# A change to a kernel

A Trainium2 kernel in raw Bass. Each change is traced through the code before it is run; then its result is given, and at the end why.

## The inputs

From the reference program:

~~~python
D_MODEL = 1024
BATCH = 1
SEQ = 512
DEPTH = 2
GRID_W = 64
CTX_LEN = 256
N_Q_HEADS = 8
N_KV_HEADS = 2
Q_PER_KV = N_Q_HEADS // N_KV_HEADS
HEAD_DIM = 64
WINDOW = 128
ATTN_BLOCK = WINDOW
ROPE_THETA = 10000.0
FNET_GROUPS = 4
FNET_GROUP_DIM = 128
ATTN_WIDTH = N_Q_HEADS * HEAD_DIM
KV_WIDTH = N_KV_HEADS * HEAD_DIM
FNET_WIDTH = FNET_GROUPS * FNET_GROUP_DIM
AB_IN_WIDTH = ATTN_WIDTH + 2 * KV_WIDTH + FNET_WIDTH
AB_OUT_WIDTH = ATTN_WIDTH + FNET_WIDTH
SGU_GROUPS = 8
SGU_GROUP_DIM = 128
SGU_WIDTH = SGU_GROUPS * SGU_GROUP_DIM
SGU_CHUNK = 128
PEER_HEADS = 8
PEER_NKEYS = 128
PEER_TOPK = 16
PEER_KEY_DIM = 256
PEER_EXPERTS = PEER_NKEYS * PEER_NKEYS
PEER_BLOCK = 128
N_MOD = 6
N_EVEN = (DEPTH + 1) // 2
N_ODD = DEPTH // 2
RMS_EPS = 1e-6
NEG_INF = -1e30
kernel_name = "hybrid_dit_swa_fnet_sgu_peer"
_drawn_inputs = setup_inputs
def setup_inputs(seed: int = 0) -> dict:
    key = jax.random.key(seed)
    ks = jax.random.split(key, 21)
    D = D_MODEL
    def nrm(k, shape, s):
        return jax.random.normal(k, shape, jnp.float32) * s
    return {
        "x": nrm(ks[0], (BATCH, SEQ, D), 1.0),
        "c": nrm(ks[1], (BATCH, D), 1.0),
        "ctx": nrm(ks[2], (BATCH, CTX_LEN, D), 1.0),
        "c_ctx": nrm(ks[3], (D,), 1.0),
        "ada_w": nrm(ks[4], (DEPTH, D, N_MOD * D), 0.3 * D ** -0.5),
        "ada_b": nrm(ks[5], (DEPTH, N_MOD * D), 0.02),
        "norm_mix_w": 1.0 + nrm(ks[6], (DEPTH, D), 0.02),
        "norm_ffn_w": 1.0 + nrm(ks[7], (DEPTH, D), 0.02),
        "ab_w_in": nrm(ks[8], (N_EVEN, D, AB_IN_WIDTH), D ** -0.5),
        "ab_w_out": nrm(ks[9], (N_EVEN, AB_OUT_WIDTH, D), AB_OUT_WIDTH ** -0.5),
        "attn_sink": nrm(ks[10], (N_EVEN, N_Q_HEADS), 0.5),
        "gs_w_in": nrm(ks[11], (N_ODD, D, 2 * SGU_WIDTH), D ** -0.5),
        "gs_norm_w": 1.0 + nrm(ks[12], (N_ODD, SGU_WIDTH), 0.02),
        "gs_w_s": nrm(ks[13], (N_ODD, SGU_GROUPS, SGU_CHUNK, SGU_CHUNK), SGU_CHUNK ** -0.5),
        "gs_b_s": 1.0 + nrm(ks[14], (N_ODD, SGU_GROUPS, SGU_CHUNK), 0.1),
        "gs_w_out": nrm(ks[15], (N_ODD, SGU_WIDTH, D), SGU_WIDTH ** -0.5),
        "peer_w_q": nrm(ks[16], (DEPTH, D, PEER_HEADS * PEER_KEY_DIM), D ** -0.5),
        "peer_keys": nrm(ks[17], (DEPTH, PEER_HEADS, 2, PEER_NKEYS, PEER_KEY_DIM // 2), (PEER_KEY_DIM // 2) ** -0.5),
        "peer_u": nrm(ks[18], (DEPTH, PEER_EXPERTS, D), D ** -0.5),
        "peer_v": nrm(ks[19], (DEPTH, PEER_EXPERTS, D), 1.0),
        "norm_out_w": 1.0 + nrm(ks[20], (D,), 0.02),
    }
def setup_inputs(seed=0):
    import zlib
    import numpy as np
    out = dict(_drawn_inputs(seed))
    spreads = {}
    factors = {'ctx': 3.51,
     'c_ctx': 2.764,
     'norm_mix_w': 5.601,
     'attn_sink': 8.0,
     'gs_norm_w': 8.0,
     'gs_b_s': 3.606,
     'norm_out_w': 2.95}
    for name, (base, spread) in spreads.items():
        noise = np.random.default_rng([zlib.crc32(name.encode()), seed]).standard_normal(out[name].shape)
        drawn = base * np.exp(spread * noise) if base else spread * noise
        out[name] = __import__('jax').numpy.asarray(drawn.astype(out[name].dtype))
    for name, factor in factors.items():
        out[name] = (out[name] * factor).astype(out[name].dtype)
    return out
~~~

## The kernel

This version passes the check below. Parts that the changes do not touch are left out, as marked.

~~~python
from contextlib import ExitStack
import numpy as np
import concourse.bass as bass
from concourse import mybir
F32 = mybir.dt.float32
F32R = mybir.dt.float32r
BF16 = mybir.dt.bfloat16
U32 = mybir.dt.uint32
ALU = mybir.AluOpType
ACT = mybir.ActivationFunctionType
AX = mybir.AxisListType
P = 128
D = 1024
KD = D // P
SEQ = 512
NB = SEQ // P
CTX = 256
NCB = CTX // P
DEPTH = 2
N_MOD = 6
HEADS, KV_HEADS, HEAD_DIM = 8, 2, 64
Q_PER_KV = HEADS // KV_HEADS
SCALE = HEAD_DIM ** -0.5
# ... lines 24 to 27 left out
PH, NKEYS, TOPK = 8, 128, 16
HS = 2 * PH
HK = PH * TOPK
TG = 8
FETCHED = 2
# ... lines 33 to 39 left out
SH_M, SC_M, G_M, SH_F, SC_F, G_F = range(N_MOD)
ROW_C, ROW_CCTX, ROW_MIX, ROW_FFN, ROW_OUT, ROW_SGU = 0, 8, 16, 32, 48, 56
SMALL_ROWS = 64
ADA_ROWS = N_MOD * KD
class Lay:
    def __init__(self, nc, tag, at, size):
        self.nc, self.tag, self.at, self.end = nc, tag, at, at + size
    def sb(self, name, shape, dt=F32):
        size = mybir.dt.size(dt)
        for n in shape[1:]:
            size *= n
        got = self.nc.alloc_sbuf_tensor_at(f"{self.tag}_{name}", shape, dt, offset=self.at)
        self.at += -(-size // 32) * 32
        assert self.at <= self.end, (name, self.at, self.end)
        return got
class Room:
# ... lines 56 to 66 left out
    def sb(self, name, shape, dt=F32):
        return self.stack.enter_context(self.nc.sbuf_tensor(f"{self.tag}_{name}", shape, dt))
    def ps(self, name, shape, dt=F32):
        return self.stack.enter_context(self.nc.psum_tensor(f"{self.tag}_{name}", shape, dt))
    def sem(self, name):
        self.sems.append(self.nc.alloc_semaphore(f"{self.tag}_{name}"))
        return self.sems[-1]
# ... lines 74 to 82 left out
def three_passes(nc, out, w_hi, w_lo, x_hi, x_lo, first, last):
    nc.tensor.matmul(out, w_hi, x_hi, start=first, stop=False)
    nc.tensor.matmul(out, w_hi, x_lo, start=False, stop=False)
    return nc.tensor.matmul(out, w_lo, x_hi, start=False, stop=last)
class Modulations:
# ... lines 88 to 92 left out
        self.nc, self.tiles, self.ada = nc, t["ada_tiles"], ada
        self.cond = room.sb("cond", [P, KD, self.COL])
        self.pick = room.sb("pick", [P, 2])
        self.bias = room.sb("bias", [P, DEPTH * ADA_ROWS])
        self.raw = [room.sb(f"raw{j}", [P, KD, D]) for j in range(2)]
        self.flat = room.sb("flat", [P, D])
        self.bank = room.ps("bank", [P, 512])
        self.s_in = [room.sem(f"vector_in{j}") for j in range(2)]
        self.s_mm, self.s_flat, self.s_taken = (room.sem(n) for n in ("vector_mm", "vector_flat", "vector_taken"))
# ... lines 102 to 138 left out
    def take_vector(self, dve, v):
        dve.wait_ge(self.s_mm, self.STEPS * v + 3)
        at = slice(v * KD, (v + 1) * KD)
# ... lines 142 to 145 left out
def front_phase(nc, t, xT, small, ident, ones, eps, iota, hi, lo, ring, mods, kvcT, mixT, mod,
                split_at, mix_at):
    TILES, ROPED, KV = 6 + FG, 5, 4
    with Room(nc, "front") as r:
# ... lines 150 to 160 left out
        S = 4
        scaled = [r.sb(f"scaled{j}", [P, SEQ]) for j in range(S)]
        modded = [r.sb(f"modded{j}", [P, SEQ]) for j in range(S)]
        w_hi = [r.sb(f"w_hi{j}", [P, KD, P], F32R) for j in range(2)]
        w_lo = [r.sb(f"w_lo{j}", [P, KD, P], F32R) for j in range(2)]
        spun = [r.sb(f"spun{j}", [P, SEQ]) for j in range(2)]
        turned = r.ps("turned", [P, 512])
        bank = [r.ps(f"bank{j}", [P, 512]) for j in range(4)]
# ... lines 169 to 175 left out
        s_square, s_pair, s_sum, s_std, s_rstd, s_gain, s_low = (
            r.sem(x) for x in ("square", "pair", "sum", "std", "rstd", "gain", "low"))
# ... lines 178 to 180 left out
        s_hi, s_lo, s_mm, s_out, s_kv, s_kept = (
            r.sem(x) for x in ("w_hi", "w_lo", "multiplied", "taken", "kv", "kv_taken"))
# ... lines 183 to 214 left out
        def _(pe):
# ... lines 216 to 221 left out
            def total(square, ps, n, first):
# ... lines 223 to 267 left out
        def _(act):
# ... lines 269 to 272 left out
            def flatten(v):
                if v >= 1:
                    act.wait_ge(mods.s_mm, mods.STEPS * v)
                for h in range(2):
                    act.wait_ge(mods.s_mm, mods.STEPS * v + h + 1)
                    act.activation(mods.flat[:, h * 512:(h + 1) * 512], bank[2 * v + h][:, :],
                                   ACT.Copy).then_inc(mods.s_flat, 1)
            def split_hi(m):
                act.wait_ge(s_w[m % 2], 16 * (m // 2 + 1))
                if m >= 2:
                    act.wait_ge(s_mm, m - 1)
                act.activation(w_hi[m % 2][:, :, :], ring[m % 2][:, :, :], ACT.Copy).then_inc(s_hi, 1)
            def take(m):
                act.wait_ge(s_kv if KV <= m < KV + 2 else s_mm, m - KV + 1 if KV <= m < KV + 2 else m + 1)
                act.activation(mixT[:, m, :], out[m % 2][:, :], ACT.Copy).then_inc(s_out, 1)
            def context(k):
                act.wait_ge(s_c_scaled, k + 1)
                act.activation(c_hi[:, k, :], scaled[k % S][:, 0:CTX], ACT.Identity,
                               bias=mod(0, SH_M, 1)[:, k:k + 1]).then_inc(s_c_moved, 1)
# ... lines 292 to 294 left out
            act.wait_ge(s_sum, 1)
            act.activation(x_rstd[:, :], out[0][:, :], ACT.Sqrt, bias=eps[:, 0:1], scale=1.0 / D).then_inc(s_std, 1)
# ... lines 297 to 300 left out
            act.wait_ge(s_sum, 2)
            act.activation(c_rstd[:, :], out[1][:, 0:CTX], ACT.Sqrt, bias=eps[:, 0:1], scale=1.0 / D).then_inc(s_std, 1)
            flatten(1)
            split_hi(0)
            for k in range(KD):
# ... lines 306 to 309 left out
                act.activation(hi[:, k, :], scaled[k % S][:, :], ACT.Identity,
                               bias=mod(0, SH_M)[:, k:k + 1]).then_inc(s_x_moved, 1)
            split_hi(1)
            for m in range(TILES):
# ... lines 314 to 319 left out
                if KV <= m < KV + 2:
                    act.wait_ge(s_mm, m + 1)
                    act.activation(kvcT[:, m - KV, :], kv[m - KV], ACT.Copy).then_inc(s_kept, 1)
        @block.vector
        def _(dve):
            nc.vector.memset(mods.cond[:, :, :], 0.0).then_inc(s_clear, 1)
            nc.vector.memset(ones[:, :], 1.0).then_inc(s_set, 1)
            nc.vector.memset(eps[:, :], EPS).then_inc(s_set, 1)
            dve.wait_ge(s_turn, 1)
            nc.vector.tensor_copy(small[:, :], turned[:, 0:SMALL_ROWS]).then_inc(s_col, 1)
            nc.vector.tensor_copy(mods.bias[:, :], turned[:, P:P + 96]).then_inc(s_col, 1)
# ... lines 331 to 333 left out
            def pairs(square, first):
                for i in range(KD // 2):
                    dve.wait_ge(s_square, first + 2 * i + 2)
                    nc.vector.tensor_tensor(square[:, 2 * i, :], square[:, 2 * i, :], square[:, 2 * i + 1, :],
                                            ALU.add).then_inc(s_pair, 1)
            def split_lo(m):
                dve.wait_ge(s_hi, m + 1)
                nc.vector.tensor_tensor(w_lo[m % 2][:, :, :], ring[m % 2][:, :, :], f32(w_hi[m % 2][:, :, :]),
                                        ALU.subtract).then_inc(s_lo, 1)
# ... lines 343 to 351 left out
            nc.vector.tensor_scalar(x_gain[:, :], mod(0, SC_M), 1.0, None, ALU.add).then_inc(s_gain, 1)
            nc.vector.tensor_scalar(c_gain[:, :], mod(0, SC_M, 1), 1.0, None, ALU.add).then_inc(s_gain, 1)
            weight = small[:, ROW_MIX:ROW_MIX + KD]
            dve.wait_ge(s_gain, 2)
            nc.vector.tensor_tensor(x_gain[:, :], x_gain[:, :], weight, ALU.mult).then_inc(s_gain, 1)
            nc.vector.tensor_tensor(c_gain[:, :], c_gain[:, :], weight, ALU.mult).then_inc(s_gain, 1)
            dve.wait_ge(s_rstd, 2)
            dve.wait_ge(s_gain, 4)
            for k in range(KD):
                if k >= S:
                    dve.wait_ge(s_x_moved, k - S + 1)
                nc.vector.scalar_tensor_tensor(out=scaled[k % S][:, :], in0=xT[:, k, :], scalar=x_gain[:, k:k + 1],
                                               in1=x_rstd[:, :], op0=ALU.mult, op1=ALU.mult).then_inc(s_x_scaled, 1)
                if k == 1:
                    split_lo(0)
            def context(k):
# ... lines 368 to 371 left out
                nc.vector.scalar_tensor_tensor(out=scaled[k % S][:, 0:CTX], in0=ctxT[:, k, :],
                                               scalar=c_gain[:, k:k + 1], in1=c_rstd[:, :], op0=ALU.mult,
                                               op1=ALU.mult).then_inc(s_c_scaled, 1)
            def context_low(k):
                dve.wait_ge(s_c_moved, k + 1)
                nc.vector.scalar_tensor_tensor(out=c_lo[:, k, :], in0=scaled[k % S][:, 0:CTX],
                                               scalar=mod(0, SH_M, 1)[:, k:k + 1], in1=f32(c_hi[:, k, :]),
                                               op0=ALU.add, op1=ALU.subtract).then_inc(s_c_low, 1)
            def rope(m):
# ... lines 381 to 383 left out
                nc.vector.tensor_tensor(spun[m % 2][:, :], bank[m % 2][:, :], sin[:, :], ALU.mult).then_inc(s_sin, 1)
                nc.vector.tensor_tensor(mixT[:, m, :], mixT[:, m, :], cos[:, :], ALU.mult).then_inc(s_cos, 1)
                dve.wait_ge(s_sin, m + 1)
                dve.wait_ge(s_cos, m + 1)
                nc.vector.tensor_tensor(mixT[:, m, :], mixT[:, m, :], spun[m % 2][:, :], ALU.add).then_inc(s_add, 1)
            split_lo(1)
            context(0)
            context(1)
            for m in range(2, TILES):
# ... lines 393 to 398 left out
                split_lo(m)
# ... lines 400 to 402 left out
def final_phase(nc, src, weight, ones, eps, plain, out):
    with Room(nc, "nout") as r:
        square = r.sb("square", [P, KD, SEQ])
        rstd = r.sb("rstd", [P, SEQ])
        total = r.ps("total", [P, 512])
        s_sq, s_pair, s_sum, s_std, s_rstd, s_n = (r.sem(x) for x in ("sq", "pair", "sum", "std", "rstd", "normed"))
        s_out = r.sem("written")
        block = r.block()
        @block.sync
        def _(sp):
            for k in range(0, KD, 2):
                sp.wait_ge(s_n, k + 2)
                sp.dma_start(out[:, k:k + 2, :], plain[:, k:k + 2, :]).then_inc(s_out, 16)
            sp.wait_ge(s_out, 16 * KD // 2)
        @block.tensor
        def _(pe):
            for i in range(KD // 2):
                pe.wait_ge(s_pair, i + 1)
                mm = nc.tensor.matmul(total[:, :], ones[:, :], square[:, 2 * i, :],
                                      start=(i == 0), stop=(i == KD // 2 - 1))
            mm.then_inc(s_sum, 1)
        @block.scalar
        def _(act):
            for k in range(KD):
                act.activation(square[:, k, :], src[:, k, :], ACT.Square).then_inc(s_sq, 1)
            act.wait_ge(s_sum, 1)
            act.activation(rstd[:, :], total[:, :], ACT.Sqrt, bias=eps[:, 0:1], scale=1.0 / D).then_inc(s_std, 1)
        @block.vector
        def _(dve):
            for i in range(KD // 2):
                dve.wait_ge(s_sq, 2 * i + 2)
                nc.vector.tensor_tensor(square[:, 2 * i, :], square[:, 2 * i, :], square[:, 2 * i + 1, :],
                                        ALU.add).then_inc(s_pair, 1)
            dve.wait_ge(s_std, 1)
            nc.vector.reciprocal(rstd[:, :], rstd[:, :]).then_inc(s_rstd, 1)
            dve.wait_ge(s_rstd, 1)
# ... lines 439 to 445 stand in the diff
        gain = r.sb("gain", [P, KD])
        S = 4
        scaled = [r.sb(f"scaled{j}", [P, SEQ]) for j in range(S)]
# ... lines 449 to 468 stand in the diff
        def _(pool):
            for k in range(KD):
                pool.wait_ge(s_moved, k + 1)
                nc.gpsimd.tensor_tensor(lo[:, k, :], modded[k % S][:, :], f32(hi[:, k, :]),
# ... lines 473 to 500 stand in the diff
                act.wait_ge(s_in[j], q * 16 + 16)
                act.wait_ge(s_mm, q * 2 + j + 1)
# ... lines 503 to 515 stand in the diff
                    act.wait_ge(s_low, k - S + 1)
# ... lines 517 to 523 stand in the diff
            for j in range(2):
                take(tiles // 2 - 1, j)
# ... lines 526 to 553 stand in the diff
    with Room(nc, "attn") as r:
        mask = r.sb("mask", [P, 2, P])
        sink = r.sb("sink", [P, HEADS])
        v = r.sb("v", [P, NB + NCB, P])
        s_sb = [r.sb(f"scores{j}", [P, KEYS]) for j in range(2)]
        prob = [r.sb(f"prob{j}", [P, KEYS]) for j in range(2)]
        pT = [r.sb(f"probT{j}", [P, KEYS // P, Q_PER_KV, P]) for j in range(2)]
        stat = r.sb("stat", [P, 2, 8])
        ps_s = [r.ps(f"ps_s{j}", [P, 2, 512]) for j in range(2)]
        ps_t = r.ps("ps_t", [P, 2, 512])
        ps_o = r.ps("ps_o", [P, 512])
        names = ("in", "vt", "v", "s", "sc", "ctx", "mx", "nm", "exp", "den", "rec", "norm", "tr", "pt", "pv",
                 "ohi", "olo", "dft")
        q = {x: r.sem(x) for x in names}
        block = r.block()
        units = [(n, g, j) for n in range(NB) for j in range(Q_PER_KV) for g in range(KV_HEADS)]
# ... lines 570 to 574 left out
        def _(sp):
# ... lines 576 to 581 left out
            for v in range(mods.FIRST + 2, mods.COUNT):
                sp.wait_ge(mods.s_mm, mods.STEPS * (v - 2) + 2)
# ... lines 584 to 586 left out
        def _(pe):
            for b in range(NB + NCB):
                src = vT[:, b * P:(b + 1) * P] if b < NB else vcT[:, (b - NB) * P:(b - NB + 1) * P]
                mm = nc.tensor.transpose(ps_t[:, b // 4, (b % 4) * P:(b % 4 + 1) * P], src, ident[:, :])
# ... lines 591 to 604 left out
            def turn(u):
# ... lines 606 to 612 left out
                for b in range(blocks):
                    mm = nc.tensor.transpose(ps_t[:, b // 4, (b % 4) * P:(b % 4 + 1) * P],
                                             prob[u % 2][:, b * P:(b + 1) * P], ident[:, :])
# ... lines 616 to 653 left out
        def _(act):
# ... lines 655 to 660 left out
            def exponentials(u):
# ... lines 662 to 668 left out
                act.activation(prob[u % 2][:, 0:c + CTX], s_sb[u % 2][:, 0:c + CTX], ACT.Exp, bias=st[:, 1:2],
                               scale=SCALE, accum_out=st[:, 2:3]).then_inc(q["exp"], 1)
                act.activation(st[:, 3:4], sink[:, h:h + 1], ACT.Exp, bias=st[:, 1:2]).then_inc(q["exp"], 1)
# ... lines 672 to 685 left out
        def _(dve):
# ... lines 687 to 691 left out
            def low_half(n):
                dve.wait_ge(q["ohi"], n + 1)
                nc.vector.tensor_tensor(lo[:, 0:Q_PER_KV, n * P:(n + 1) * P],
                                        ps_o[:, :].rearrange("p (j n) -> p j n", n=P),
                                        f32(hi[:, 0:Q_PER_KV, n * P:(n + 1) * P]), ALU.subtract).then_inc(q["olo"], 1)
            def front(u):
# ... lines 698 to 704 left out
                for i, (b, side) in enumerate(spans(n)):
# ... lines 706 to 708 left out
                    else:
                        last = nc.vector.tensor_tensor(s_sb[u % 2][:, part], ps_s[u % 2][:, 0, part], mask[:, side, :],
# ... lines 711 to 714 left out
                dve.sem_inc(q["sc"], 1)
# ... lines 716 to 744 left out
def fourier_phase(nc, t, fT, tables, hi, lo, ring):
    with Room(nc, "fft") as r:
# ... lines 747 to 750 left out
        s_a, s_mid, s_y, s_hi, s_lo = (r.sem(x) for x in ("a", "mid", "y", "hi", "lo"))
# ... lines 752 to 796 left out
def sgu_phase(nc, t, zT, small, ident, eps, hi, lo, ring):
    with Room(nc, "sgu") as r:
# ... lines 799 to 801 left out
        square = r.sb("square", [P, D])
# ... lines 803 to 834 left out
        def _(act):
            for b in range(NB):
# ... lines 837 to 841 left out
                act.activation(stat[:, b, 1:2], stat[:, b, 0:1], ACT.Sqrt, bias=eps[:, 0:1],
                               scale=1.0 / D).then_inc(q["std"], 1)
# ... lines 844 to 847 left out
        def _(dve):
# ... lines 849 to 860 left out
            def low(g):
                dve.wait_ge(q["hi"], g + 1)
                nc.vector.tensor_tensor(lo[:, g, :], prod[g % 2][:, :], f32(hi[:, g, :]), ALU.subtract).then_inc(q["lo"], 1)
            for g in range(SGU_G):
# ... lines 865 to 867 left out
                nc.vector.scalar_tensor_tensor(
# ... lines 869 to 871 left out
                    op0=ALU.mult, op1=ALU.add).then_inc(q["sv"], 1)
                dve.wait_ge(q["sv"], g + 1)
                if g >= 2:
                    dve.wait_ge(q["lo"], g - 1)
                nc.vector.tensor_tensor(prod[g % 2][:, :], gated[g % 2][:, :, :].rearrange("p b n -> p (b n)"),
                                        zT[:, g, :], ALU.mult).then_inc(q["pr"], 1)
# ... lines 878 to 882 left out
        self.of, self.turn, self.before = [], [], []
# ... lines 884 to 891 left out
class Experts:
    def __init__(self, nc, room, l, split_at):
        half = NKEYS * P * 4
        at = -(-nc.sbuf_base // 32) * 32
# ... lines 896 to 900 left out
        self.w_hi = [asks.sb(f"w_hi{j}", [P, KD, P], F32R) for j in range(3)]
        self.w_lo = [asks.sb(f"w_lo{j}", [P, KD, P], F32R) for j in range(3)]
# ... lines 903 to 913 left out
        self.square = norms.sb("square", [P, KD, SEQ])
        self.rstd = norms.sb("rstd", [P, SEQ])
        self.gain = norms.sb("gain", [P, KD])
# ... lines 917 to 941 left out
        self.ring = spare.sb("ring", [P, KD, P])
# ... lines 943 to 945 left out
def peer_phase(nc, t, l, out_w, out_gate, xT, x_dram, hi, lo, ring, both, norm, ident, iota, one, gate, q):
    with Room(nc, f"exp{l}") as r:
        hs, hd = both[:, 0, :, :], both[:, 1, :, :]
        ones, eps, norm_weight, norm_shift, norm_scale = norm
        DB = NB - FETCHED
        GROUPS = P // TG
        SLOTS = 2 * FETCHED * HK
# ... lines 953 to 988 left out
        asked = [ring[0], ring[1], q.third]
        raw = [ring[0], ring[1], q.ring]
# ... lines 991 to 995 left out
        spans = [(0, SLOTS)] * 4 + [(FIRST_ROWS, SLOTS)]
# ... lines 997 to 999 left out
        spans += [(HK + 2, HALF), (HK + 14, SLOTS)]
        rows += [x[:, :] for x in q.late]
        spans += [(NEAR, SLOTS)] * len(q.late)
        plan = Rows(SLOTS, spans)
# ... lines 1004 to 1009 left out
        outs = r.ps("out", [P, 2, 512])
        dn = r.ps("down", [P, KD, DENSE])
        ps_t = r.ps("ps_t", [P, 2, 512])
        ps_g = [dn[:, 4 * j:4 * j + 4, :].rearrange("p m n -> p (m n)").rearrange("p (k n) -> p k n", k=TG)
                for j in range(2)]
        query = [dn[:, 2 * j:2 * j + 2, :].rearrange("p m n -> p (m n)") for j in range(2)]
        later = [dn[:, 4 + 2 * j, 0:NKEYS] for j in range(2)]
        turned = [outs[:, :, :].rearrange("p j n -> p (j n)"), dn[:, 4:8, :].rearrange("p m n -> p (m n)")]
        scores = [ps_t[:, j, 0:LATER * NKEYS].rearrange("p (b n) -> p b n", n=NKEYS) for j in range(2)]
        total = ps_t[:, 1, :]
        s_taken = r.sem("taken")
        s_square, s_pair, s_sum, s_std, s_rstd, s_gain, s_scaled, s_moved, s_low, s_later_score = (
            r.sem(x) for x in ("square", "pair", "sum", "std", "rstd", "gain", "scaled", "moved", "low", "later_scored"))
        s_w = [r.sem(f"w_in{j}") for j in range(len(asked))]
        s_keys, s_spill, s_rows, s_hi, s_lo, s_asked, s_q, s_score, s_held, s_top, s_later = (
            r.sem(x) for x in ("keys_in", "spilled", "turned_rows", "hi", "lo", "asked", "query", "scored", "later_held",
# ... lines 1026 to 1032 stand in the diff
        s_share = r.sem("shares_known")
        s_d, s_less, s_exp, s_pack, s_apart, s_hot, s_eidx, s_used, s_gelu, s_wt, s_spread, s_post, s_res = (
            r.sem(x) for x in ("chain", "less", "exp", "packed", "apart", "hot", "experts_known", "row_used",
                               "dots_activated", "row_weights", "gates_spread", "acts_spread", "residual_added"))
        block = r.block()
        @block.sync
        def _(sp):
            w = [out_w[i] for i in range(KD)] + [t["w_peer_q"][l][m] for m in range(HS)]
            for i in range(2):
                sp.sem_inc(s_w[i], 16)
            sp.dma_start(asked[2][:, :, :], w[2]).then_inc(s_w[2], 16)
            sp.dma_start(q.keys[:, :, :], t["keysT"][l]).then_inc(s_keys, 16)
            sp.dma_start(q.iota_ak[:, :, :], t["iota_ak"]).then_inc(s_spill, 16)
            for i in range(3, ITEMS):
                sp.wait_ge(s_lo, i - 2)
                sp.dma_start(asked[i % 3][:, :, :], w[i]).then_inc(s_w[i % 3], 16)
                if i == KD + 2:
                    sp.wait_ge(s_taken, KD)
                    sp.dma_start(x_dram, xT[:, :, :]).then_inc(s_spill, 16)
            v_dram = t["peer_v"].rearrange("(c p) d -> c p d", p=P)
            for c in range(2 * NKEYS):
                if c < 2:
                    sp.wait_ge(s_lo, ITEMS - 2 + c)
                elif c == 2:
                    sp.wait_ge(s_asked, ITEMS)
                else:
                    sp.wait_ge(s_mm, c - R + 1)
                if c < NKEYS:
                    sp.dma_start(raw[c % R][:, :, :], t["uT"][l][c]).then_inc(s_in[c % R], 16)
# ... lines 1062 to 1067 stand in the diff
                pool.wait_ge(s_hi, m + 1)
                nc.gpsimd.tensor_tensor(q.w_lo[m % 3][:, :, :], asked[m % 3][:, :, :], f32(q.w_hi[m % 3][:, :, :]),
                                        ALU.subtract).then_inc(s_lo, 1)
            def fetch(n):
                b, k = (n % HALF) // HK, n % HK
                if n == 0:
                    pool.wait_ge(s_spill, 32)
                    pool.wait_ge(s_eidx, 1)
                elif n == 2 * TOPK:
                    pool.wait_ge(s_eidx, 2)
                elif n == 4 * TOPK:
                    pool.wait_ge(s_eidx, 3)
                elif n == HK:
                    pool.wait_ge(s_eidx, 4)
                j = plan.of[n]
                if plan.before[n] >= 0:
                    pool.wait_ge(s_used, plan.before[n] + 1)
# ... lines 1085 to 1088 left out
                elif j == OWN:
                    pool.wait_ge(s_used, HK)
# ... lines 1091 to 1094 left out
                nc.gpsimd.indirect_dma_start(
                    out=rows[j], out_offset=None, in_=t["u_rows"] if n < HALF else t["peer_v"],
                    in_offset=bass.IndirectOffsetOnAxis(ap=q.eidx[:, b, k:k + 1], axis=0)).then_inc(s_row[j], 16)
            def low(k):
                pool.wait_ge(s_moved, k + 1)
                nc.gpsimd.tensor_tensor(lo[:, k, :].rearrange("p (b n) -> p b n", b=2), both[:, :, k, :],
                                        f32(hi[:, k, :]).rearrange("p (b n) -> p b n", b=2),
                                        ALU.subtract).then_inc(s_low, 1)
            pool.wait_ge(s_lo, 2)
            for i in range(2, KD + 2):
                split_lo(i)
            for k in range(KD):
                low(k)
            for m in range(2, HS):
                split_lo(KD + m)
# ... lines 1110 to 1112 left out
            for n in range(FIRST_ROWS, SLOTS):
                fetch(n)
        @block.tensor
        def _(pe):
            def project(i):
                pe.wait_ge(s_lo, i + 1)
                if i >= 2:
                    pe.wait_ge(s_taken, i - 1)
                for k in range(KD):
                    mm = three_passes(nc, query[i % 2], q.w_hi[i % 3][:, k, :], q.w_lo[i % 3][:, k, :],
                                      hi[:, k, :], lo[:, k, :], k == 0, k == KD - 1)
                mm.then_inc(s_asked, 1)
            def sum_pair(j):
                pe.wait_ge(s_pair, j + 1)
                nc.tensor.matmul(total, ones[:, :], q.square[:, 2 * j, :], start=(j == 0), stop=False)
# ... lines 1128 to 1134 left out
            mm.then_inc(s_sum, 1)
            def ask(m):
                i = KD + m
                pe.wait_ge(s_lo, i + 1)
# ... lines 1139 to 1181 left out
            def up(c):
                pe.wait_ge(s_in[c % R], 16 * (c // R + 1))
# ... lines 1184 to 1188 left out
                mm.then_inc(s_mm, 1)
# ... lines 1190 to 1204 left out
            def down(c):
                at = NKEYS + c
                pe.wait_ge(s_in[at % R], 16 * (at // R + 1))
# ... lines 1208 to 1212 left out
                mm.then_inc(s_mm, 1)
# ... lines 1214 to 1223 left out
            pe.wait_ge(s_act, NKEYS)
            for b in range(FETCHED):
                pe.wait_ge(s_used, HALF + (b + 1) * HK)
# ... lines 1227 to 1231 left out
        def _(act):
            def split_hi(m):
                act.wait_ge(s_w[m % 3], 16 * (m // 3 + 1))
                if m >= 3:
                    act.wait_ge(s_asked, m - 2)
                act.activation(q.w_hi[m % 3][:, :, :], asked[m % 3][:, :, :], ACT.Copy).then_inc(s_hi, 1)
# ... lines 1238 to 1249 left out
            for k in range(KD):
                act.wait_ge(s_scaled, k + 1)
                act.activation(both[:, :, k, :], q.scaled[k % 4][:, :, :], ACT.Identity, bias=norm_shift[:, k:k + 1])
                act.activation(hi[:, k, :].rearrange("p (b n) -> p b n", b=2), q.scaled[k % 4][:, :, :], ACT.Identity,
                               bias=norm_shift[:, k:k + 1]).then_inc(s_moved, 1)
# ... lines 1255 to 1298 left out
            def one_hots(g, half):
# ... lines 1300 to 1305 left out
                for side in range(2):
                    for k in range(TG // 2):
                        act.activation(heavy[:, side, k, :], iota[:, :, 0], ACT.Abs, scale=2.0,
                                       bias=q.index[:, b, side, first + k:first + k + 1]).then_inc(s_apart, 1)
                for k in range(TG // 2):
                    act.wait_ge(s_apart, h * TG + k + 1)
                    act.activation(heavy[:, 0, k, :], heavy[:, 0, k, :], ACT.Relu,
                                   bias=q.share[:, b, 0, first + k:first + k + 1],
                                   scale=q.share[:, b, 1, first + k:first + k + 1])
                act.wait_ge(s_apart, (h + 1) * TG)
                act.activation(heavy[:, 1, :, :], heavy[:, 1, :, :], ACT.Relu, bias=one[:, 0:1],
                               scale=-1.0).then_inc(s_hot, 1)
# ... lines 1318 to 1350 left out
        def _(dve):
# ... lines 1352 to 1402 left out
            def route(b, step, heads=(0, PH)):
# ... lines 1404 to 1426 left out
                elif step in (2, 5):
# ... lines 1428 to 1430 left out
                    if step == 5:
                        last = nc.vector.tensor_tensor(q.less[:, ORDER.index(b) % 2, hs_of, :], q.best[:, hs_of, :],
# ... lines 1433 to 1458 left out
                elif step < 22:
                    side, part = (step - 10) // 6, (step - 10) % 6
                    if part == 0:
                        at = q.place[:, side, ks].rearrange("p (h k) -> p h k", k=TOPK)
# ... lines 1463 to 1479 left out
                elif b < FETCHED:
# ... lines 1481 to 1484 left out
                    nc.vector.tensor_single_scalar(q.eidx[:, b, ks], q.parts[:, 0, ks], float(l * NKEYS * NKEYS),
                                                   ALU.add).then_inc(s_eidx, 1)
            def softmax(b):
# ... lines 1488 to 1494 left out
                last = nc.vector.tensor_tensor(to.rearrange("p (h k) -> p h k", k=TOPK), less,
# ... lines 1496 to 1500 left out
            def columns(b):
                dve.wait_ge(s_turn, b - FETCHED + 1)
                at = ps_t[:, 0, 0:2 * P].rearrange("p (c n) -> p c n", n=P)
                mark(nc.vector.tensor_scalar(q.index[:, b - FETCHED, :, :], at, -2.0, None, ALU.mult))
                mark(nc.vector.tensor_copy(q.share[:, b - FETCHED, 0, :], ps_t[:, 0, 2 * P:3 * P]))
                nc.vector.tensor_scalar(q.share[:, b - FETCHED, 1, :], ps_t[:, 0, 2 * P:3 * P], -1.0, None,
                                        ALU.mult).then_inc(s_share, 1)
            def spread(g):
# ... lines 1509 to 1512 left out
                nc.vector.tensor_tensor(cut, cut, ps_g[g % 2][:, :, 0:c].rearrange("p k n -> p n k"),
                                        ALU.mult).then_inc(s_spread, 1)
            def post(p):
# ... lines 1516 to 1518 left out
                if n1 == P:
                    cut = gates[:, :, pair, :].rearrange("p b c n -> p b (c n)")
                    last = nc.vector.tensor_tensor(cut, cut, held[:, :, :, :].rearrange("p b c n -> p b (c n)"), ALU.mult)
                else:
                    cut = gates[:, 0, pair, 0:n0]
                    last = nc.vector.tensor_tensor(cut, cut, held[:, 0, :, 0:n0], ALU.mult)
                    if n1 > 0:
                        cut = gates[:, 1, pair, 0:n1]
                        last = nc.vector.tensor_tensor(cut, cut, held[:, 1, :, 0:n1], ALU.mult)
                last.then_inc(s_post, 1)
            def slot(i):
                b, k = (i % HALF) // HK, i % HK
                row = rows[plan.of[i]]
                if i >= HALF and k == 0:
                    dve.wait_ge(s_gelu, b + 1)
                    settled()
                    nc.vector.tensor_tensor(q.dots[:, b, :], q.dots[:, b, :], q.prob[:, b, :],
                                            ALU.mult).then_inc(s_wt, 1)
                    dve.wait_ge(s_wt, b + 1)
                dve.wait_ge(s_row[plan.of[i]], 16 * (plan.turn[i] + 1))
                if i < HALF:
                    nc.vector.tensor_tensor_reduce(out=row, in0=row, in1=own[:, b, :], scale=1.0, scalar=0.0,
                                                   op0=ALU.mult, op1=ALU.add,
                                                   accum_out=q.dots[:, b, k:k + 1]).then_inc(s_used, 1)
                elif k == 0:
                    nc.vector.tensor_scalar(acc[:, b, :], row, q.dots[:, b, 0:1], None, ALU.mult).then_inc(s_used, 1)
                else:
                    dve.wait_ge(s_used, i)
                    nc.vector.scalar_tensor_tensor(out=acc[:, b, :], in0=row, scalar=q.dots[:, b, k:k + 1],
                                                   in1=acc[:, b, :], op0=ALU.mult, op1=ALU.add).then_inc(s_used, 1)
            for i in range(2):
                dve.wait_ge(s_hi, i + 1)
                nc.vector.tensor_tensor(q.w_lo[i][:, :, :], asked[i][:, :, :], f32(q.w_hi[i][:, :, :]),
                                        ALU.subtract).then_inc(s_lo, 1)
            for i in range(KD):
                dve.wait_ge(s_asked, i + 1)
                nc.vector.scalar_tensor_tensor(out=xT[:, i, :], in0=query[i % 2], scalar=out_gate[:, i:i + 1],
                                               in1=xT[:, i, :], op0=ALU.mult, op1=ALU.add).then_inc(s_taken, 1)
                if i in (2, 4, 6):
                    j = i // 2 - 1
                    dve.wait_ge(s_square, 2 * j + 2)
                    nc.vector.tensor_tensor(q.square[:, 2 * j, :], q.square[:, 2 * j, :], q.square[:, 2 * j + 1, :],
                                            ALU.add).then_inc(s_pair, 1)
            nc.vector.tensor_scalar(q.gain[:, :], norm_scale, 1.0, None, ALU.add).then_inc(s_gain, 1)
            dve.wait_ge(s_gain, 1)
            nc.vector.tensor_tensor(q.gain[:, :], q.gain[:, :], norm_weight, ALU.mult).then_inc(s_gain, 1)
            dve.wait_ge(s_std, 1)
            nc.vector.reciprocal(q.rstd[:, :], q.rstd[:, :]).then_inc(s_rstd, 1)
            dve.wait_ge(s_rstd, 1)
            dve.wait_ge(s_gain, 2)
            for k in range(KD):
# ... lines 1570 to 1573 left out
                nc.vector.scalar_tensor_tensor(out=q.scaled[k % 4][:, :, :].rearrange("p b n -> p (b n)"),
                                               in0=xT[:, k, :], scalar=q.gain[:, k:k + 1], in1=q.rstd[:, :],
                                               op0=ALU.mult, op1=ALU.mult).then_inc(s_scaled, 1)
# ... lines 1577 to 1588 left out
            for i in range(SHIFT, SLOTS):
# ... lines 1590 to 1598 left out
                if i == max(COLUMNS_AT):
                    settled()
                    dve.sem_inc(s_routed, 1)
# ... lines 1602 to 1605 left out
            dve.wait_ge(s_used, SLOTS)
            dve.wait_ge(s_back, 32)
            dve.wait_ge(s_mm, 2 * NKEYS)
            for m in range(KD):
                nc.vector.scalar_tensor_tensor(out=xT[:, m, PICKED:SEQ], in0=dn[:, m, :], scalar=gate[:, m:m + 1],
                                               in1=q.back[:, m, :], op0=ALU.mult, op1=ALU.add
                                               ).then_inc(s_res, 1)
            for b in range(FETCHED):
                dve.wait_ge(s_accT, b + 1)
                sums = (outs if b == 0 else ps_t)[:, :, :].rearrange("p j n -> p (j n)")
                at = slice(b * P, (b + 1) * P)
                for m in range(KD):
                    nc.vector.scalar_tensor_tensor(out=xT[:, m, at], in0=sums[:, m * P:(m + 1) * P],
                                                   scalar=gate[:, m:m + 1], in1=hd[:, m, at],
                                                   op0=ALU.mult, op1=ALU.add).then_inc(s_res, 1)
def program(nc, t, out):
    x_dram = nc.dram_tensor("stream", (P, KD, SEQ), F32, kind="Internal").ap()
    with Room(nc, "all") as r:
        xT = r.sb("xT", [P, KD, SEQ])
        split_at = -(-nc.sbuf_base // 32) * 32
        hi = r.sb("h_hi", [P, KD, SEQ], F32R)
        lo = r.sb("h_lo", [P, KD, SEQ], F32R)
        small = r.sb("small", [P, SMALL_ROWS])
        ada = r.sb("ada", [P, 2, DEPTH * ADA_ROWS])
        ident = r.sb("ident", [P, P])
        ones = r.sb("ones", [P, P])
        eps = r.sb("eps", [P, 1])
        iota_b = r.sb("iota_b", [P, NKEYS, 2], BF16)
        ring = [r.sb(f"ring{j}", [P, KD, P]) for j in range(2)]
# ... lines 1635 to 1640 stand in the diff
            mix_at = -(-nc.sbuf_base // 32) * 32
            mixT = m0.sb("mixT", [P, 6 + FG, SEQ])
            front_phase(nc, t, xT, small, ident, ones, eps, iota_b, hi, lo, ring, mods, kvcT, mixT, mod,
                        split_at, mix_at)
            tables = (m0.sb("chan", [P, 2 * P]), m0.sb("seq_c", [P, NB, SEQ]), m0.sb("seq_s", [P, NB, SEQ]))
            attention_phase(nc, t, mixT, kvcT[:, 0, :], mixT[:, 5, :], kvcT[:, 1, :], ident, hi, lo, tables, mods)
            fourier_phase(nc, t, mixT[:, 6:6 + FG, :], tables, hi, lo, ring)
        for l in range(DEPTH):
            if l == 1:
# ... lines 1650 to 1659 stand in the diff
                q = Experts(nc, pr, l, split_at)
                peer_phase(nc, t, l, t["w_gs_out" if l else "w_ab_out"], mod(l, G_M), xT, x_dram, hi, lo, ring, both,
                           (ones, eps, ffn_w, mod(l, SH_F), mod(l, SC_F)), ident, iota_b, ones, mod(l, G_F), q)
        with Room(nc, "final") as fr:
            y = fr.sb("y", [P, KD, SEQ])
            final_phase(nc, xT, small[:, ROW_OUT:ROW_OUT + KD], ones, eps, y, out)
def tiles_of(w):
    k, n = w.shape
    return w.reshape(k // P, P, n // P, P).transpose(2, 1, 0, 3)
def channels_first(x):
    return x.reshape(x.shape[0], KD, P).transpose(2, 1, 0)
def constants():
    half = HEAD_DIM // 2
    inv = np.float32(THETA) ** (-np.arange(0, half, 2, dtype=np.float32) / half)
    tok = np.arange(SEQ)
    row = (tok // GRID_W).astype(np.float32)[:, None] * inv
    col = (tok % GRID_W).astype(np.float32)[:, None] * inv
    cos, sin, swap = np.zeros((P, SEQ)), np.zeros((P, SEQ)), np.zeros((P, P))
# ... lines 1678 to 1690 left out
    cn, sn = dft(SEQ)
    blocks = lambda a: a.reshape(NB, P, SEQ).transpose(1, 0, 2)
# ... lines 1693 to 1697 left out
    out["iota_ak"] = np.broadcast_to(np.arange(TOPK)[None, :, None], (P, TOPK, TOPK)).astype(mybir.dt.np(BF16))
    out["iota_b"] = np.broadcast_to(np.arange(NKEYS)[None, :, None], (P, NKEYS, 2)).astype(mybir.dt.np(BF16))
    return out
def kernel(**inputs):
# ... lines 1702 to 1712 left out
    arrays = {
        "xT": channels_first(a["x"][0]), "ctxT": channels_first(a["ctx"][0]),
        "small_rows": np.concatenate(rows).reshape(SMALL_ROWS, P),
        "ada_b_rows": a["ada_b"].reshape(DEPTH * ADA_ROWS, P),
        "ada_tiles": a["ada_w"].reshape(DEPTH, KD, P, N_MOD, D).transpose(0, 3, 2, 1, 4).reshape(-1, P, KD, D),
        "w_in": tiles_of(w_in), "w_ab_out": tiles_of(w_out),
        "w_gs_in": tiles_of(a["gs_w_in"][0]), "w_gs_out": tiles_of(a["gs_w_out"][0]),
# ... lines 1720 to 1722 left out
        "keysT": a["peer_keys"].reshape(DEPTH, HS, NKEYS, P).transpose(0, 3, 1, 2),
        "uT": a["peer_u"].reshape(DEPTH, NKEYS, NKEYS, KD, P).transpose(0, 1, 4, 3, 2),
# ... lines 1725 to 1737 left out
~~~

## The check

Each version is built for the chip and then run in the instruction-level simulator with its race detector on. The run must end, and the outputs must be finite and agree with the reference within bounds. A version can fail by a data race, a semaphore race, a deadlock, NaN or inf, wrong values, a read of memory that it has not written, or a refusal by the build. The simulator fills memory that was never written with NaN and refuses most reads of bytes that still belong to an earlier tile.

## Change 1, to the kernel above

~~~diff
--- before.py
+++ after.py
@@ -439,7 +439,7 @@
             for k in range(KD):
                 nc.vector.scalar_tensor_tensor(out=plain[:, k, :], in0=src[:, k, :], scalar=weight[:, k:k + 1],
                                                in1=rstd[:, :], op0=ALU.mult, op1=ALU.mult).then_inc(s_n, 1)
-def entry_phase(nc, tag, ring, w, tiles, src, weight, shift, scale, hi, lo, ones, eps, take_act):
+def entry_phase(nc, tag, ring, w, tiles, src, weight, shift_pair, scale, hi, lo, ones, eps, take_act):
     with Room(nc, tag) as r:
         square = r.sb("square", [P, KD, SEQ])
         rstd = r.sb("rstd", [P, SEQ])
@@ -449,20 +449,29 @@
         modded = [r.sb(f"modded{j}", [P, SEQ]) for j in range(S)]
         w_hi = [r.sb(f"w_hi{j}", [P, KD, P], F32R) for j in range(2)]
         w_lo = [r.sb(f"w_lo{j}", [P, KD, P], F32R) for j in range(2)]
+        weighed = [r.sb(f"weighed{j}", [P, KD, P]) for j in range(2)]
+        raised = [r.sb(f"raised{j}", [P, SEQ]) for j in range(2)]
+        moved = r.sb("moved", [P, 2, 2])
         out = [r.ps(f"out{j}", [P, 512]) for j in range(2)]
         total = r.ps("total", [P, 512])
+        shifted = r.ps("shifted", [P, 2, 2])
+        shift = shift_pair[:, 0, :]
         s_in = [r.sem(f"in{j}") for j in range(2)]
         s_square, s_pair, s_sum, s_std, s_rstd, s_gain, s_scaled, s_moved, s_low = (
             r.sem(x) for x in ("square", "pair", "sum", "std", "rstd", "gain", "scaled", "moved", "low"))
         s_hi, s_lo, s_mm, s_out = (r.sem(x) for x in ("hi", "lo", "multiplied", "taken"))
+        s_weighed, s_raised = r.sem("weighed"), r.sem("raised")
         block = r.block()
         @block.sync
         def _(sp):
             for j in range(2):
-                sp.dma_start(ring[j][:, :, :], w[j]).then_inc(s_in[j], 16)
-            with sp.Fori(1, tiles // 2) as it:
+                sp.sem_inc(s_in[j], 16)
+            for j in range(2):
+                sp.wait_ge(s_mm, 2 + j + 1)
+                sp.dma_start(ring[j][:, :, :], w[2 + j]).then_inc(s_in[j], 16)
+            with sp.Fori(2, tiles // 2) as it:
                 for j in range(2):
-                    sp.wait_ge(s_lo, it * 2 + j - 1)
+                    sp.wait_ge(s_lo, it * 2 + j - 3)
                     sp.dma_start(ring[j][:, :, :], w[bass.ds(it * 2 + j, 1)].rearrange("o p k n -> (o p) k n")
                                  ).then_inc(s_in[j], 16)
         @block.gpsimd
@@ -473,28 +482,41 @@
                                         ALU.subtract).then_inc(s_low, 1)
         @block.tensor
         def _(pe):
-            for i in range(KD // 2):
-                pe.wait_ge(s_pair, i + 1)
-                mm = nc.tensor.matmul(total[:, :], ones[:, :], square[:, 2 * i, :], start=(i == 0),
-                                      stop=(i == KD // 2 - 1))
-            mm.then_inc(s_sum, 1)
+            def sums():
+                for i in range(KD // 2):
+                    pe.wait_ge(s_pair, i + 1)
+                    mm = nc.tensor.matmul(total[:, :], ones[:, :], square[:, 2 * i, :], start=(i == 0),
+                                          stop=(i == KD // 2 - 1))
+                mm.then_inc(s_sum, 1)
             pe.sem_inc(s_mm, 2)
             for j in range(2):
+                pe.wait_ge(s_weighed, j + 1)
+                for k in range(KD):
+                    nc.tensor.matmul(out[j][:, :], weighed[j][:, k, :], src[:, k, :], start=(k == 0), stop=(k == KD - 1))
+                    mm = nc.tensor.matmul(shifted[:, j, :], ring[j][:, k, :], shift_pair[:, :, k], start=(k == 0),
+                                          stop=(k == KD - 1))
+                    if j == 0 and k == 3:
+                        sums()
+                mm.then_inc(s_mm, 1)
+            def tile(n, j):
+                for k in range(KD):
+                    mm = three_passes(nc, out[j][:, :], w_hi[j][:, k, :], w_lo[j][:, k, :], hi[:, k, :], lo[:, k, :],
+                                      k == 0, k == KD - 1)
+                mm.then_inc(s_mm, 1)
+            for j in range(2):
                 pe.wait_ge(s_lo, j + 1)
+                pe.wait_ge(s_raised, j + 1)
                 for k in range(KD):
                     if j == 0:
                         pe.wait_ge(s_low, k + 1)
                     mm = three_passes(nc, out[j][:, :], w_hi[j][:, k, :], w_lo[j][:, k, :], hi[:, k, :], lo[:, k, :],
                                       k == 0, k == KD - 1)
                 mm.then_inc(s_mm, 1)
-            with pe.Fori(1, tiles // 2) as it:
+            with pe.Fori(2, tiles // 2) as it:
                 for j in range(2):
-                    pe.wait_ge(s_lo, it * 2 + j + 1)
+                    pe.wait_ge(s_lo, it * 2 + j - 1)
                     pe.wait_ge(s_out, it * 2 + j - 1)
-                    for k in range(KD):
-                        mm = three_passes(nc, out[j][:, :], w_hi[j][:, k, :], w_lo[j][:, k, :], hi[:, k, :], lo[:, k, :],
-                                          k == 0, k == KD - 1)
-                    mm.then_inc(s_mm, 1)
+                    tile(it, j)
         @block.scalar
         def _(act):
             def split_hi(q, j):
@@ -503,13 +525,11 @@
                 act.activation(w_hi[j][:, :, :], ring[j][:, :, :], ACT.Copy).then_inc(s_hi, 1)
             def take(q, j):
                 act.wait_ge(s_mm, q * 2 + j + 3)
-                take_act(q * 2 + j, out[j][:, :]).then_inc(s_out, 1)
+                take_act(q * 2 + j, out[j][:, :], None).then_inc(s_out, 1)
             for k in range(KD):
                 act.activation(square[:, k, :], src[:, k, :], ACT.Square).then_inc(s_square, 1)
-            split_hi(0, 0)
             act.wait_ge(s_sum, 1)
             act.activation(rstd[:, :], total[:, :], ACT.Sqrt, bias=eps[:, 0:1], scale=1.0 / D).then_inc(s_std, 1)
-            split_hi(0, 1)
             for k in range(KD):
                 act.wait_ge(s_scaled, k + 1)
                 if k >= S:
@@ -517,7 +537,13 @@
                 act.activation(modded[k % S][:, :], scaled[k % S][:, :], ACT.Identity, bias=shift[:, k:k + 1])
                 act.activation(hi[:, k, :], scaled[k % S][:, :], ACT.Identity,
                                bias=shift[:, k:k + 1]).then_inc(s_moved, 1)
-            with act.Fori(0, tiles // 2 - 1) as it:
+                if k == 3:
+                    split_hi(1, 0)
+            split_hi(1, 1)
+            for j in range(2):
+                act.wait_ge(s_raised, j + 1)
+                take_act(j, raised[j][:, :], moved[:, j, 0:1]).then_inc(s_out, 1)
+            with act.Fori(1, tiles // 2 - 1) as it:
                 for j in range(2):
                     take(it, j)
                     split_hi(it + 1, j)
@@ -526,28 +552,42 @@
         @block.vector
         def _(dve):
             def split_lo(q, j):
-                dve.wait_ge(s_hi, q * 2 + j + 1)
+                dve.wait_ge(s_hi, q * 2 + j - 1)
                 nc.vector.tensor_tensor(w_lo[j][:, :, :], ring[j][:, :, :], f32(w_hi[j][:, :, :]),
                                         ALU.subtract).then_inc(s_lo, 1)
+            def weigh(j):
+                dve.wait_ge(s_in[j], 16)
+                nc.vector.tensor_tensor(weighed[j][:, :, :], ring[j][:, :, :],
+                                        gain[:, :].unsqueeze(2).broadcast_to([P, KD, P]), ALU.mult).then_inc(s_weighed, 1)
+            def raise_ahead(j):
+                dve.wait_ge(s_mm, 2 + j + 1)
+                nc.vector.tensor_copy(moved[:, j, :], shifted[:, j, :])
+                nc.vector.tensor_tensor(raised[j][:, :], out[j][:, :], rstd[:, :], ALU.mult).then_inc(s_raised, 1)
+            nc.vector.tensor_scalar(gain[:, :], scale, 1.0, None, ALU.add).then_inc(s_gain, 1)
+            dve.wait_ge(s_gain, 1)
+            nc.vector.tensor_tensor(gain[:, :], gain[:, :], weight, ALU.mult).then_inc(s_gain, 1)
+            dve.wait_ge(s_gain, 2)
+            weigh(0)
             for i in range(KD // 2):
                 dve.wait_ge(s_square, 2 * i + 2)
                 nc.vector.tensor_tensor(square[:, 2 * i, :], square[:, 2 * i, :], square[:, 2 * i + 1, :],
                                         ALU.add).then_inc(s_pair, 1)
-            nc.vector.tensor_scalar(gain[:, :], scale, 1.0, None, ALU.add).then_inc(s_gain, 1)
-            dve.wait_ge(s_gain, 1)
-            nc.vector.tensor_tensor(gain[:, :], gain[:, :], weight, ALU.mult).then_inc(s_gain, 1)
-            split_lo(0, 0)
+            weigh(1)
             dve.wait_ge(s_std, 1)
             nc.vector.reciprocal(rstd[:, :], rstd[:, :]).then_inc(s_rstd, 1)
             dve.wait_ge(s_rstd, 1)
-            dve.wait_ge(s_gain, 2)
             for k in range(KD):
                 if k >= S:
                     dve.wait_ge(s_moved, k - S + 1)
                 nc.vector.scalar_tensor_tensor(out=scaled[k % S][:, :], in0=src[:, k, :], scalar=gain[:, k:k + 1],
                                                in1=rstd[:, :], op0=ALU.mult, op1=ALU.mult).then_inc(s_scaled, 1)
-            split_lo(0, 1)
-            with dve.Fori(0, tiles // 2 - 1) as it:
+                if k == 3:
+                    raise_ahead(0)
+                if k == 6:
+                    split_lo(1, 0)
+            raise_ahead(1)
+            split_lo(1, 1)
+            with dve.Fori(1, tiles // 2 - 1) as it:
                 for j in range(2):
                     split_lo(it + 1, j)
 def attention_phase(nc, t, qkT, kcT, vT, vcT, ident, hi, lo, tables, mods):
@@ -1026,7 +1066,7 @@
                                "top", "later_top"))
         s_in = [r.sem(f"in{j}") for j in range(R)]
         s_row = [r.sem(f"row_in{j}") for j in range(len(rows))]
-        s_back = r.sem("stream_back")
+        s_back, s_next = r.sem("stream_back"), r.sem("next_in")
         s_mm, s_act, s_halves, s_gev, s_turn, s_accT = (
             r.sem(x) for x in ("multiplied", "activated", "half_groups_multiplied", "gates_taken", "turned", "sums_turned"))
         s_routed, s_own = r.sem("routed"), r.sem("own_rows")
@@ -1062,6 +1102,12 @@
                 else:
                     sp.dma_start(raw[c % R][:, :, :].rearrange("p k n -> p (k n)"),
                                  v_dram[l * NKEYS + c - NKEYS]).then_inc(s_in[c % R], 16)
+            if l + 1 < DEPTH:
+                sp.wait_ge(s_mm, 2 * NKEYS)
+                sp.wait_ge(s_used, SLOTS - 8)
+                for j in range(2):
+                    sp.dma_start(ring[j][:, :, :], t["w_gs_in"][j]).then_inc(s_next, 16)
+                sp.wait_ge(s_next, 32)
         @block.gpsimd
         def _(pool):
             def split_lo(m):
@@ -1635,6 +1681,9 @@
         def mod(l, which, cond=0):
             at = (l * N_MOD + which) * KD
             return ada[:, cond, at:at + KD]
+        def shifts(l, which):
+            at = (l * N_MOD + which) * KD
+            return ada[:, :, at:at + KD]
         with Room(nc, "mix0") as m0:
             kvcT = m0.sb("kvcT", [P, 2, CTX])
             mods = Modulations(nc, m0, t, ada)
@@ -1650,10 +1699,11 @@
                 with Room(nc, "mix1") as m1:
                     zT = m1.sb("zT", [P, 2 * KD, SEQ])
                     entry_phase(nc, "gsin", ring, t["w_gs_in"], 2 * KD, xT, small[:, ROW_MIX + KD:ROW_MIX + 2 * KD],
-                                mod(1, SH_M), mod(1, SC_M), hi, lo, ones, eps,
-                                take_act=lambda k, ps: nc.scalar.activation(
-                                    zT[:, bass.ds(k, 1), :].rearrange("p o n -> p (o n)"), ps, ACT.Gelu_apprx_tanh))
-                    sgu_phase(nc, t, zT, small, ident, eps, hi, lo, ring)
+                                shifts(1, SH_M), mod(1, SC_M), hi, lo, ones, eps,
+                                take_act=lambda k, ps, bias: nc.scalar.activation(
+                                zT[:, bass.ds(k, 1), :].rearrange("p o n -> p (o n)"), ps, ACT.Gelu_apprx_tanh,
+                                bias=0.0 if bias is None else bias))
+                sgu_phase(nc, t, zT, small, ident, eps, hi, lo, ring)
             ffn_w = small[:, ROW_FFN + l * KD:ROW_FFN + (l + 1) * KD]
             with Room(nc, f"peer{l}") as pr:
                 both = pr.sb("both", [P, 2, KD, PICKED])
~~~

### Trace

1. Hunks in order.
   - `entry_phase` takes `shift_pair`.
   - New SBUF `weighed`, `raised`, `moved`; new PSUM `shifted` [P,2,2]; new semaphores `s_weighed`, `s_raised`.
   - SP: `s_in` is raised by hand, tiles 2 and 3 load after `s_mm` 3 and 4, and the Fori starts at 2.
   - PE: tiles 0 and 1 use plain fp32 `weighed`, plus `shifted`, with `sums()` inside; the split tiles start at pair 1.
   - ACT: `take_act` gains a bias, and `split_hi` starts at q=1.
   - DVE: gain moves first; `weigh` and `raise_ahead` are new; `split_lo` counts shift by 2.
   - Peer phase: `s_next` and a prefetch into `ring`.
   - Program: `shifts`, the new lambda, and `sgu_phase` at a different indentation.

2. Prefetch. Does `ring` hold `w_gs_in[0]` and `[1]` at entry? For l=0, SP waits `s_mm` 2*NKEYS, after the last `raw` read, then loads both and waits `s_next` 32. Whether rows also live in `ring` is in left-out lines; the visible `raw` users are closed by `sp.wait_ge(s_mm, 2 * NKEYS)`.

3. SP in entry. `sem_inc(s_in[j], 16)` satisfies `weigh`'s wait of 16. The reload of `ring[0]` needs `s_mm` 3: the PE's initial 2 plus the end of group j=0. That group waited for `s_weighed` 1, so both readers of `ring[0]` are finished. `ring[1]` likewise needs 4. Fori it=2, j=0 waits `s_lo` 1, which is the `split_lo(1,0)` increment. Last trip it=7, j=1 waits `s_lo` 12. Increments run 1..14 for tiles 2..15, and tile 13 is number 12: correct.

4. ACT counts. `split_hi(1,0)` waits `s_in[0]` 32 and `s_mm` 3. `split_hi(2,0)` waits `s_in` 48 and `s_mm` 5, which is tile 2 finished. `take(1,0)` waits `s_mm` 5; `take(7,1)` waits 18 = 2+16. The numbers agree.

5. PE counts. Tile 2 waits `s_lo` 1 and `s_raised` 1, so `out[0]` has been read by DVE. At it=2, j=0 it waits `s_lo` 3 and `s_out` 3: the two early takes give 2 and `take(1,0)` gives 3. At it=7, j=1 it waits `s_lo` 14 and `s_out` 14. No count is off.

6. Deadlock? PE j=0 needs `weigh(0)`, which DVE issues before the pair sums. At k=3 `sums()` needs four pairs, fed by ACT squares that wait for nothing new. PE j=1 needs `weigh(1)`, issued before DVE waits `s_std`. DVE k=3 waits `s_mm` 3, which needs nothing later from DVE. DVE k=6 waits `s_hi` 1; ACT gives it after its own k=3, with SP's reload released by `s_mm` 3. ACT from k=4 needs `s_low`, supplied by Pool. No cycle appears.

7. Operands. `weighed`, `ring`, `src` and `shift_pair` are all F32, so no dtype is mixed. The `shifted` output is 2 columns, `out` is 512: each within a bank. `raised` is a PSUM input times SBUF `rstd`, one PSUM tensor. The arithmetic is (W·gain)ᵀx·rstd + Wᵀshift, as needed. `gain` is waited for with `s_gain` 2 before `weigh(0)`, and `rstd` with `s_rstd` 1 before `raise_ahead`. New SBUF is about 8+4 KiB, small.

8. Accumulation. `sums()` opens a group in `total` while `out[0]` and `shifted` are open; these are different banks, so their bits stay separate. In `shifted`, j=1's start clears the bank's bits after j=0's group has ended. Per the Trainium skill's PSUM page only bits are cleared, not data, so `shifted[:, 0, :]` keeps its values.

9. Is the read of `shifted` apart from the writes in its bank? DVE's `raise_ahead(0)` waits only `dve.wait_ge(s_mm, 2 + j + 1)` = 3 and issues `tensor_copy(moved[:, 0, :], shifted[:, 0, :])`. After incrementing `s_mm` to 3, PE waits only `s_weighed` 2, which `weigh(1)` provided before DVE reached `s_std`. It then writes `shifted[:, 1, :]` eight times. Both halves are 16 bytes of one tensor, so one bank, on all four quadrants. The next PE wait on DVE's reads is `s_raised` at tile 2, after these writes. Nothing orders the copy against j=1's matmuls.

10. Do they meet in time? After `sums()`, PE has four fp32 k-steps of group 0, then eight of group 1, several microseconds. DVE meanwhile waits for Sqrt, runs the reciprocal and four `scaled` instructions, then copies. The copy plausibly falls inside group 1. The Trainium skill's PSUM page says two engines in one bank and quadrant collide even at disjoint columns, and asks for guarding by bank. This is a conflict by that rule.

11. `raise_ahead(0)` also reads `out[0]` while PE writes `out[1]`: separate [P,512] tensors fill separate banks. ACT reading `total` meets PE in `out` and `shifted`, other banks. Those close. The `shifted` copy for j=1 waits `s_mm` 4 and PE writes that bank no more.

12. `moved` has no increment of its own; DVE's following `tensor_tensor` raises `s_raised`. VectorE is a strict FIFO queue and the next instruction starts after the pipe drains, so ACT's bias read after `s_raised` is covered.

13. Program hunk. `zT` is allocated in `with Room(nc, "mix1") as m1:`, and `sgu_phase(...)` now stands at the column of that `with`. The room has exited, so its 32 KiB per partition is released; the `sgu` room allocates `square`, `prod`, `gated` and others from the same base. `sgu_phase` still reads `zT[:, g, :]` in its last multiply. Its own tensors thus overlie live `zT` bytes, overwritten by DVE, ACT or DMA while other engines still read `zT`, with waits written for disjoint buffers. Which bytes meet is in left-out lines, but overlap from the base is certain.

14. Weighing. Two faults stand. The bank conflict on `shifted` comes first in program order, in `entry_phase`. The released `zT` comes next and shows as unordered overlapping accesses, as stale-tile reads or as wrong values. The first points to a race, and the second may too. Reads of overwritten bytes are the main alternative, should the detector judge by bytes rather than by bank. The forecast is a data race.

Verdict before the run: it fails with a data race (chance of passing: 5 in 100).

### Result

The version failed with a data race.

~~~text
PsumBankConflict: PSUM bank conflict (core 0): DVE READ(gsin_shifted) and the earlier PE WRITE(gsin_shifted) both use PSUM bank 3, partitions 0-31, and nothing orders them: the earlier instruction is PE instruction #3904 and engine DVE is only synchronized with PE instructions through #3896.
Prior Instruction I-13927 :  PE Matmult out=[dt.float32@gsin_shifted_set+2:[[4, 128], [1, 2]]] in=[dt.float32@all_ada_set+51:[[192, 128], [96, 2]], dt.float32@all_ring1_set+384:[[1024, 128], [1, 128]]] start_tensor_calc=False stop_tensor_calc=False tile_size=(128, 128) tile_position=(0, 0) 
Current Instruction I-14188 : DVE TensorCopy wait:S[gsin_multiplied]>=3 out=[dt.float32@gsin_moved_set:[[4, 128], [1, 2]]] in=[dt.float32@gsin_shifted_set:[[4, 128], [1, 2]]] 
~~~

## Trying a fix

Step 9 found this: the DVE TensorCopy after `gsin_multiplied` 3 is synchronized with PE only through #3896, while group 1's matmul #3904 writes bank 3. Each group gets its own bank, which adds no wait. Step 13's early release of `zT` is mended too.

~~~diff
--- before.py
+++ after.py
@@ -455,5 +455,5 @@
         out = [r.ps(f"out{j}", [P, 512]) for j in range(2)]
         total = r.ps("total", [P, 512])
-        shifted = r.ps("shifted", [P, 2, 2])
+        shifted = r.ps("shifted", [P, 2, 512])
         shift = shift_pair[:, 0, :]
         s_in = [r.sem(f"in{j}") for j in range(2)]
@@ -494,5 +494,5 @@
                 for k in range(KD):
                     nc.tensor.matmul(out[j][:, :], weighed[j][:, k, :], src[:, k, :], start=(k == 0), stop=(k == KD - 1))
-                    mm = nc.tensor.matmul(shifted[:, j, :], ring[j][:, k, :], shift_pair[:, :, k], start=(k == 0),
+                    mm = nc.tensor.matmul(shifted[:, j, 0:2], ring[j][:, k, :], shift_pair[:, :, k], start=(k == 0),
                                           stop=(k == KD - 1))
                     if j == 0 and k == 3:
@@ -562,5 +562,5 @@
             def raise_ahead(j):
                 dve.wait_ge(s_mm, 2 + j + 1)
-                nc.vector.tensor_copy(moved[:, j, :], shifted[:, j, :])
+                nc.vector.tensor_copy(moved[:, j, :], shifted[:, j, 0:2])
                 nc.vector.tensor_tensor(raised[j][:, :], out[j][:, :], rstd[:, :], ALU.mult).then_inc(s_raised, 1)
             nc.vector.tensor_scalar(gain[:, :], scale, 1.0, None, ALU.add).then_inc(s_gain, 1)
@@ -1704,5 +1704,5 @@
                                 zT[:, bass.ds(k, 1), :].rearrange("p o n -> p (o n)"), ps, ACT.Gelu_apprx_tanh,
                                 bias=0.0 if bias is None else bias))
-                sgu_phase(nc, t, zT, small, ident, eps, hi, lo, ring)
+                    sgu_phase(nc, t, zT, small, ident, eps, hi, lo, ring)
             ffn_w = small[:, ROW_FFN + l * KD:ROW_FFN + (l + 1) * KD]
             with Room(nc, f"peer{l}") as pr:
~~~

With banks 0 and 1 for `out` and 2 for `total`, `shifted` fills banks 3 and 4, so the copy of half 0 meets no write to half 1. Five of eight banks are used. `sgu_phase` again runs while `zT` is held, as before the change. No wait or count moves. The remaining risk is a fault later in the run that the stop at `gsin_shifted` hid; the recounted waits show none. Chance of passing: 88 in 100.

The patched version passed the check.

The run bears out the bank cause: with the halves of `shifted` in separate banks, no conflict is reported. It is no proof for a chip, where the patched version was not run. The patch cures the fault, keeps group 1 free to run beside the copy and gives up only one PSUM bank. The `sgu_phase` hunk was never tested alone. In the forecast, the banks of `out` and `total` are inferred; the message prints only bank 3.

## Why change 1 failed

By the skill's PSUM page, two engines in one bank and quadrant must be ordered, even at disjoint columns. Before the change there was no `shifted`: each `out[j]` filled a bank of its own, and `s_out` ordered its read before PE wrote it again. A chip would be harmed if the accesses coincide: the page gives `PSUM_COLLISION`, status 1004, and mostly wrong data for the reader.

The trace in hindsight. Step 9 decided it: it named the read, the write and the missing wait before the run. Step 10's guess that the copy falls inside group 1 fits the reported write, which is one of that group's.

Step 12 is false in "the next instruction starts after the pipe drains": the Trainium skill's VectorE page says that an instruction that is not held starts earlier, and that DRAIN is no visibility fence. Strict FIFO and the increment on the following multiply remain, and the patched version keeps both.

Step 13 named a second fault, `sgu_phase` outside `mix1`. The patched version indents it back. Its effect was not run, and "overlap from the base is certain" rested on left-out lines of `Room` and `sgu_phase`, so the overlap is only likely. Step 2 left open, rightly, whether rows also live in `ring`.

To carry over. When two engines access parts of one PSUM tensor, reads included, check that the parts lie in different banks or different 32-partition quadrants, or that a wait orders one access after the other; disjoint columns do not separate them.
